# A change to a kernel

A Trainium2 kernel in raw Bass. Each change is traced through the code before it is run; then its result is given, and at the end why.

## The inputs

From the reference program:

~~~python
D_MODEL = 2048
BATCH = 1
SEQ = 256
DEPTH = 1
GRID_W = 64
CTX_LEN = 256
N_MOD = 6
RMS_EPS = 1e-6
RWKV_HEAD = 64
RWKV_DIM = D_MODEL
RWKV_HEADS = RWKV_DIM // RWKV_HEAD
N_DIR = 2
DECAY_LORA = 96
ICLR_LORA = 96
GATE_LORA = 256
LNX_EPS = 64e-5
GMLP_DIM = D_MODEL // 2
CHUNK = 128
GMLP_GROUPS = 8
GMLP_GROUP_CH = GMLP_DIM // GMLP_GROUPS
LN_EPS = 1e-5
D_FF = 5632
OFF_K = RWKV_DIM
OFF_V = 2 * RWKV_DIM
OFF_DEC = 3 * RWKV_DIM
OFF_ICLR = OFF_DEC + N_DIR * DECAY_LORA
OFF_GATE = OFF_ICLR + N_DIR * ICLR_LORA
RWKV_COLS = OFF_GATE + GATE_LORA
OFF_GATES = RWKV_COLS + 2 * GMLP_DIM
IN_COLS = OFF_GATES + 2 * D_MODEL
kernel_name = "hybrid_rwkv7_chunkmlp_convffn_dit_layer"
~~~

The reference program's inputs, by name, type and shape:

~~~text
x: float32 [1, 256, 2048]
c: float32 [1, 2048]
ctx: float32 [1, 256, 2048]
c_ctx: float32 [2048]
w_mod: float32 [1, 2048, 12288]
b_mod: float32 [1, 12288]
g_pre1: float32 [1, 2048]
g_post1: float32 [1, 2048]
g_pre2: float32 [1, 2048]
g_post2: float32 [1, 2048]
w_in: float32 [1, 2048, 12928]
conv_rwkv: float32 [1, 3, 6784]
w0: float32 [1, 2, 2048]
w_decay_up: float32 [1, 2, 96, 2048]
a0: float32 [1, 2, 2048]
w_iclr_up: float32 [1, 2, 96, 2048]
w_gate_up: float32 [1, 256, 2048]
k_k: float32 [1, 2048]
k_a: float32 [1, 2048]
r_k: float32 [1, 32, 64]
lnx_g: float32 [1, 2048]
lnx_b: float32 [1, 2048]
ln_v_g: float32 [1, 1024]
ln_v_b: float32 [1, 1024]
w_spatial: float32 [1, 8, 128, 128]
b_spatial: float32 [1, 8, 128]
w_proj_a: float32 [1, 2048, 2048]
w_proj_b: float32 [1, 1024, 2048]
w_out: float32 [1, 2048, 2048]
w_up: float32 [1, 2048, 11264]
conv_ffn: float32 [1, 3, 3, 11264]
w_down: float32 [1, 5632, 2048]
~~~

## The kernel

This version passes the check below. Parts that the changes do not touch are left out, as marked.

~~~python
from contextlib import ExitStack
import numpy as np
import concourse.bass as bass
from concourse import mybir
F32 = mybir.dt.float32
F32R = mybir.dt.float32r
ALU = mybir.AluOpType
ACT = mybir.ActivationFunctionType
P = 128
D = 2048
KT = D // P
T = 256
TT = 512
HEAD = 64
C = 64
NCH = TT // C
# ... lines 17 to 21 left out
FF = 5632
FT = FF // P
GRID = 64
ROWS = T // GRID
NMOD = 6 * KT
REG = KT * P
LEVELS = 6
DECAY_C = float(np.exp(-0.5))
# ... lines 30 to 36 stand in the diff
KK_MIN = 1e-24
LN_SHIFT = 20
PK, PR, PV, PW0, PA0, PKK, PKA, PRK, PLG, PLB, PHW0, PHA0, PHKA, POKA = 0, 3, 6, 9, 11, 13, 14, 15, 16, 17, 18, 20, 22, 23
NPAR = 18
NPARX = 24
PHASES = [("mod", (8, 8, 8, 8)), ("lora", (2, 2, 1, 1)), ("pair", (PAIRS, PAIRS, PAIRS, 4 * PAIRS)),
          ("gv", (2, 2, 2, 2)), ("gu", (2, 2, 2, 2)), ("merge", (KT,) * 4), ("out", (4,) * 4),
          ("up", (FT // 2,) * 4), ("down", (KT,) * 4)]
SPLIT = {"gu": 0, "merge": GG, "out": GG + 4 * KT, "up": GG + 5 * KT, "down": GG + 5 * KT + 2 * FT}
POOL_COLS = 4 * P
def width(phase, r):
    if phase == "down":
        return FT // 4 * P
# ... lines 50 to 57 left out
def layer_kernel(nc, io):
    ctx = ExitStack()
    with ctx:
        def sb(name, *shape):
            return ctx.enter_context(nc.sbuf_tensor(name, list(shape), F32))
        def bank(name):
            return ctx.enter_context(nc.psum_tensor(name, [P, 512], F32))
        def sem(name):
            return ctx.enter_context(nc.semaphore(name))
        at_ring = (nc.sbuf_base + 31) // 32 * 32
        ring = sb("ring", P, 4, REG)
        at_hT = nc.sbuf_base
        hT = sb("hT", P, KT, TT)
        at_arena = nc.sbuf_base
        arena = sb("arena", P, ARENA)
        def rounded(name, base, offset, *shape):
            return nc.alloc_sbuf_tensor_at(name, [P, *shape], F32R, offset=base + 4 * offset)
        ident = sb("ident", P, P)
        ones = sb("ones", P, P)
        blk = sb("blk", P, P)
        score_mask = sb("score_mask", P, 2, P)
        off_mask = sb("off_mask", P, 2, LEVELS, C)
        eye2 = sb("eye2", P, C)
        scan_mask = sb("scan_mask", P, TT)
        modT = sb("modT", P, NMOD, 2)
        bmod = sb("bmod", P, NMOD)
        gains = sb("gains", P, 4, KT)
        scal = sb("scal", P, 8)
        cvec = sb("cvec", P, KT, 2)
        csil = sb("csil", P, KT, 2)
        csilp = sb("csilp", P, KT, QUAD)
        part_sum = sb("part_sum", P, 2)
        params = sb("params", P, PAIRS, NPAR)
        paramx = sb("paramx", P, PAIRS, NPARX)
        par_a = sb("par_a", P, NPARX)
        par_ak = sb("par_ak", P, NPARX)
        par_v = sb("par_v", P, NPARX)
        par_vk = sb("par_vk", P, NPARX)
        par_vo = sb("par_vo", P, NPARX)
# ... lines 97 to 102 stand in the diff
            v = arena[:, top[0]:top[0] + n]
            top[0] += n
            assert top[0] <= ARENA, top
            if len(shape) == 1:
                return v
            names = "abcd"[:len(shape)]
            return v.rearrange("p (" + " ".join(names) + ") -> p " + " ".join(names),
                               **{k: s for k, s in zip(names, shape)})
        lora_act = view(4, TT)
        gate_act = view(2, T)
        lora_w = view(6, P)
        kx, rx, vx, kkx = view(TT), view(T), view(TT), view(TT)
        eN = [view(TT) for _ in range(2)]
        kk2, kkn = eN[0], eN[1]
        ew = [view(TT) for _ in range(2)]
        ea = [view(TT) for _ in range(2)]
        cumP = [view(TT) for _ in range(2)]
# ... lines 120 to 123 left out
        kdir = [view(TT) for _ in range(2)]
        X = [view(NCH, 2, C) for _ in range(2)]
        KRn = [view(NCH, 2, C) for _ in range(2)]
        KR = [view(NCH, 2, C) for _ in range(2)]
        SC = [[view(NCH, 2, C) for _ in range(2)] for _ in range(2)]
# ... lines 129 to 135 stand in the diff
        bon = view(T)
        yd = [view(T) for _ in range(2)]
        mod_sb = arena[:, top[0] - 2 * T:top[0]].rearrange("p (a b) -> p a b", b=P)
        rhs_sb = [view(C) for _ in range(2)]
        ST = [[view(HEAD) for _ in range(2)] for _ in range(2)]
        STw = [view(HEAD) for _ in range(2)]
        ra, rb, rc, yr_out = view(T), view(T), view(T), view(T)
        x_sq = arena[:, 8192:8192 + KT * TT].rearrange("p (a b) -> p a b", a=KT)
        def at(offset, *shape):
            top[0] = offset
            return view(*shape)
        xT = at(0, KT, T)
        yg_lo = at(GG * T, GG, T)
        w_hi = at(KT * T, 2, REG)
        FFA = KT * T + 2 * REG
        vg = at(FFA, 2, G)
# ... lines 152 to 157 left out
        ug = [view(T) for _ in range(2)]
        vcur = [view(2, P) for _ in range(2)]
        ssp = [view(T) for _ in range(2)]
        assert top[0] <= FFA + 2 * KT * T
        m_lo = at(FFA + KT * T, KT, T)
        sq = view(KT, T)
        yr = at(FFA + 3 * KT * T, KT, T)
        top[0] += KT * T
        sga, sgb = view(T), view(T)
# ... lines 167 to 175 stand in the diff
        mixT = hT[:, :, 0:T]
        x_out = w_hi.rearrange("p a b -> p (a b)").rearrange("p (a b) -> p a b", a=KT)
        h2_lo = hT[:, :, 0:T]
        w_hi_r = rounded("w_hi_r", at_arena, KT * T, 2, REG)
# ... lines 180 to 187 left out
        ff_hi_r = rounded("ff_hi_r", at_arena, FFA, FT, T)
        ff_lo_r = rounded("ff_lo_r", at_arena, FFA + FT * T, FT, T)
        hT_r = rounded("hT_r", at_hT, 0, KT, TT)
        h_lo_r = hT_r[:, :, T:TT]
        h2_lo_r, h2_hi_r = hT_r[:, :, 0:T], hT_r[:, :, T:TT]
# ... lines 193 to 196 left out
        Q = [bank(f"Q{n}") for n in range(4)]
        loaded = [sem(f"region{r}_loaded") for r in range(4)]
        used = [sem(f"region{r}_used") for r in range(4)]
        consts_ld = sem("consts_loaded")
        x_ld = sem("x_loaded")
        seen = sem("waits_seen")
# ... lines 203 to 241 left out
        yr_stored = sem("rwkv_out_stored")
        yr_free = sem("rwkv_out_buffer_free")
        yr_ld = sem("rwkv_out_reloaded")
        xt_sb = sem("token_major_copied")
# ... lines 246 to 251 stand in the diff
        zz_ps = [sem(f"inverse_z_done{d}") for d in range(2)]
        rhs_ps = [sem(f"rhs_done{d}") for d in range(2)]
        rhs_cp = [sem(f"rhs_copied{d}") for d in range(2)]
        u_ps = [sem(f"u_done{d}") for d in range(2)]
# ... lines 256 to 311 left out
        def chunks(v):
            return v.rearrange("p (c t) -> p c t", t=C)
        class Steps:
            def __init__(self, eng, s):
                self.eng, self.sem, self.base, self.n, self.seen = eng, s, 0, 0, 0
                self.fixed = 0
            def tick(self, ins):
                ins.then_inc(self.sem, 1)
                self.n += 1
                return self.n
            def need(self, n):
                if n > self.seen:
                    self.eng.wait_ge(self.sem, self.base + n)
                    self.seen = n
            def enter(self, i, per):
                self.fixed += self.n
                self.base = i * per + self.fixed
                self.n = self.seen = 0
                self.per = per
            def straight(self):
                self.fixed += self.n
                self.base = self.fixed
                self.n = self.seen = 0
            def leave(self, passes):
# ... lines 336 to 338 left out
                self.n = self.seen = 0
        def lora_cols(n):
            return TT if n < 4 else T
        def lora_tile(n):
            return lora_act[0:LORA, n] if n < 4 else gate_act[:, n - 4]
# ... lines 344 to 349 stand in the diff
            return v[:, :, None].to_broadcast([P, v.shape[-1], n])
        block = ctx.enter_context(nc.Block())
        @block.sync
        def _(sp):
            def load(r, phase, k, i, per, src):
                sp.wait_ge(used[r], i * per + (loads_before(phase)[r] + k + 1))
                n = src.shape[-1] if len(src.shape) == 2 else None
                p = src.shape[0]
                sp.dma_start(ring[0:p, r, 0:n], src).then_inc(loaded[r], 16)
            sp.dma_start(cvec[:], io["cvec"]).then_inc(consts_ld, 16)
            for t, name in ((ident, "ident"), (ones, "ones"), (blk, "blk"), (score_mask, "score_mask"),
                            (off_mask, "off_mask"), (eye2, "eye2"), (scan_mask, "scan_mask"), (bmod, "bmod"),
                            (gains, "gains"), (params, "params"), (conv_lora, "conv_lora"), (scal, "scal"),
                            (part_sum, "part_sum")):
                sp.dma_start(t[:], io[name]).then_inc(consts_ld, 16)
# ... lines 365 to 409 left out
            sp.dma_start(conv_all, io["conv_ffn"]).then_inc(cw_ld, 16)
# ... lines 411 to 434 left out
        def _(pe):
            mm = nc.tensor.matmul
# ... lines 437 to 440 left out
            def small():
                pe.sem_inc(seen, 1)
            for r in range(4):
                pe.sem_inc(used[r], 1)
            pe.sem_inc(proj_ps, 1)
            pe.sem_inc(pair_done, 1)
            pe.sem_inc(rs_rdy, 1)
            pe.sem_inc(kr_cp, 4)
            pe.sem_inc(yr_free, 1)
# ... lines 450 to 464 left out
            pe.wait_ge(consts_ld, 16 * NCONST)
            pe.wait_ge(csil_rdy, 1)
            pe.sem_inc(mod_cp, 1)
            pe.sem_inc(mod_rdy, 1)
            pe.sem_inc(mod_sum, 1)
            def mod_four(i):
# ... lines 471 to 474 left out
                pe.sem_inc(seen, 1)
# ... lines 476 to 498 left out
            pe.sem_inc(pb_free[0], 1)
            pe.sem_inc(pb_free[1], 1)
# ... lines 501 to 510 left out
            def item(p, n):
# ... lines 512 to 514 left out
                if n == SSQ:
                    pe.wait_ge(kksq_rdy, p + 1)
                    mm(PB[SSQ % 2][:, :], blk[:, :], kk2, start=True, stop=True).then_inc(proj_ps, 1)
# ... lines 518 to 521 left out
            def gv_part(h, bank, lo, hi):
                for x in range(lo, hi):
# ... lines 524 to 527 left out
                    last = mm(bank[n][:, :], hT[:, kt, n * P:(n + 1) * P], ring[:, r, (kt % 4) * 512:(kt % 4 + 1) * 512],
# ... lines 529 to 538 left out
            def body(i, more):
# ... lines 540 to 542 left out
                for ch in range(NCH):
                    for h in range(2):
                        hr = slice(64 * h, 64 * h + 64)
                        last = mm(CH[0][hr, ch * C:(ch + 1) * C], vx[:, ch * C:(ch + 1) * C], ident[:, hr],
# ... lines 547 to 549 left out
                mm(CH[1][:, 0:T], blk[:, :], rc, start=True, stop=True)
                for k in range(2):
                    last = mm(CH[1][:, T:2 * T], lora_w[:, 4 + k, :], gate_act[:, k], start=(k == 0), stop=(k == 1))
                last.then_inc(gb_ps, 1)
                pe.wait_ge(rs_rdy, i + 1)
                for d in range(2):
# ... lines 556 to 559 left out
                    for s in range(2):
                        for c in range(4):
                            for h in range(2):
                                rows = slice(64 * h, 64 * h + 64)
                                ch = 4 * s + c
                                if s == 0:
                                    last = mm(Q[h][:, c * P:(c + 1) * P], X[d][rows, ch], KRn[d][rows, ch],
                                              start=True, stop=True)
                                else:
                                    last = mm(Q[2 + h][:, c * C:(c + 1) * C], X[d][rows, ch], KRn[d][rows, ch, 0],
# ... lines 570 to 575 left out
                    for s in range(2):
                        pe.wait_ge(sc_sb, i * 4 + 2 * d + s + 1)
                        for c in range(4):
                            ch = 4 * s + c
                            last = nc.tensor.transpose(Q[2 * s + 1][:, c * P:(c + 1) * P], X[d][:, ch], ident[:, :])
                        last.then_inc(xt_ps, 1)
                    for ch in range(NCH):
                        for h in range(2):
                            rows, orow = slice(64 * h, 64 * h + 64), slice(64 - 64 * h, 128 - 64 * h)
                            last = mm(Q[0][orow, ch * C:(ch + 1) * C], KRn[d][rows, ch, 0], X[d][rows, ch, 1 - h],
# ... lines 586 to 588 left out
                        project(i + 1, 1, *((10, 12), (14, KT))[d])
                    else:
                        gv_part(0, PB, *((4, 6), (8, 10))[d])
                pe.wait_ge(xt_sb, i * 4 + 4)
# ... lines 593 to 606 stand in the diff
                        between(i + 1, 3 * lv)
                    else:
                        behind_last(3 * lv)
                    for d in range(2):
# ... lines 611 to 625 stand in the diff
                            region(3, "pair", lv - 1, i, 4)
                            mod_tile(3, CH[1], lv - 1)
                        if more >= 1:
                            between(i + 1, 3 * lv + 1 + d)
                        else:
                            behind_last(3 * lv + 1 + d)
# ... lines 632 to 634 left out
                for s in range(NCH):
                    if more >= 1 and 1 <= s <= 6:
                        project(i + 1, 2, s + 9, s + 10)
                    for d in range(2):
                        ch = chunk_at(d, s)
                        if s:
                            pe.wait_ge(st_sb[d], i * 7 + s)
                        else:
                            pe.wait_ge(z_rdy[d], i * LEVELS + LEVELS)
                        small()
                        for h in range(2):
                            rows, orow = slice(64 * h, 64 * h + 64), slice(64 - 64 * h, 128 - 64 * h)
                            last = mm(CH[d][orow, 0:C], SC[d][h][rows, ch, 0], VU[d][rows, ch, h],
                                      start=True, stop=(s == 0))
                            if s:
                                last = mm(CH[d][orow, 0:C], KR[d][rows, ch, 0], ST[d][s % 2][rows, :],
# ... lines 651 to 658 left out
                    for d in range(2):
                        ch = chunk_at(d, s)
                        pe.wait_ge(rhs_cp[d], i * NCH + s + 1)
                        small()
                        for h in range(2):
                            hr = slice(64 - 64 * h, 128 - 64 * h)
                            last = mm(CH[d][hr, C:2 * C], ZU[d][hr, ch], rhs_sb[d][hr, :], start=True, stop=True)
# ... lines 666 to 668 left out
                    for d in range(2):
                        ch = chunk_at(d, s)
                        for h in range(2):
                            pe.wait_ge(u_sb[d][h], i * NCH + s + 1)
                        if s < NCH - 1:
                            for h in range(2):
                                last = mm(CH[d][64 * h:64 * h + 64, 2 * C:3 * C], XT[d][:, ch, 64 * h:64 * h + 64],
                                          VU[d][:, ch, h], start=True, stop=True)
                            last.then_inc(st_ps[d], 1)
                    for d in range(2):
                        ch = chunk_at(d, s)
                        if s >= 4:
                            if s > 4:
                                pe.wait_ge(y_sb[d], i * 4 + s - 4)
                            for h in range(2):
                                rows = slice(64 * h, 64 * h + 64)
                                mm(Q[2 * d][rows, 0:C], VU[d][:, ch, h], SC[d][h][:, ch, 1], start=True, stop=False)
                            for h in range(2):
                                rows = slice(64 * h, 64 * h + 64)
                                last = mm(Q[2 * d][rows, 0:C], ST[d][s % 2][rows, :], KR[d][rows, ch, 1],
# ... lines 689 to 693 left out
                mm(Q[0][:, 0:T], blk[:, :], ra, start=True, stop=True).then_inc(mean_ps, 1)
# ... lines 695 to 697 left out
                mm(Q[1][:, 0:T], blk[:, :], rb, start=True, stop=True).then_inc(var_ps, 1)
# ... lines 699 to 721 left out
            pe.sem_inc(yg_rdy, 2)
            pe.sem_inc(gs_ps, 2)
# ... lines 724 to 740 left out
            pe.sem_inc(me_act, 2)
            pe.sem_inc(m_rdy, 1)
# ... lines 743 to 758 left out
            pe.sem_inc(o_sb, 4)
# ... lines 760 to 763 left out
            def out_four(i, first):
                for r in range(4):
# ... lines 766 to 772 left out
                    if r or not first:
                        pe.wait_ge(o_sb, i * 4 + r + 4)
                        add_square(sq[:, bass.ds(i * 4 + r - 1, 1), :].rearrange("p a b -> p (a b)"),
                                   first=first and r == 1)
# ... lines 777 to 784 left out
            pe.sem_inc(up_cv, 2)
            pe.sem_inc(ff_rdy, 2)
# ... lines 787 to 799 left out
            pe.sem_inc(dn_sb, 2)
            def down_two(i, first):
                for q in range(2):
                    pe.wait_ge(dn_sb, i * 2 + q + 1)
                    for r in range(4):
                        split_tile("down", i * 2 + q, r)
                        if first and q == 0:
                            pe.wait_ge(pool_lo, GG + KT + (r + 1) * (FT // 4))
# ... lines 808 to 820 left out
        def _(act):
# ... lines 822 to 830 left out
            act.wait_ge(consts_ld, 16 * NCONST)
# ... lines 832 to 857 left out
            def centre(p, n, par):
                product(n, "pair", 0, p, 1)
                c = (PK, PR, PV)[n]
                f((kx, rx, vx)[n], PB[SLOT[n] % 2][:, 0:T if n == 1 else TT], ACT.Identity, scale=par[:, c + 1:c + 2]).then_inc(cv_mid, 1)
# ... lines 862 to 890 left out
            def body(i, more):
# ... lines 892 to 895 left out
                for h in range(2):
                    hr = slice(64 * h, 64 * h + 64)
# ... lines 898 to 913 left out
                for s in range(NCH):
# ... lines 915 to 919 left out
                    if s >= 4:
                        for d in range(2):
                            ch = chunk_at(d, s)
                            act.wait_ge(y_ps[d], i * 4 + s - 3)
                            f(yd[d][:, ch * C:(ch + 1) * C], Q[2 * d][:, 0:C], ACT.Copy).then_inc(y_sb[d], 1)
# ... lines 925 to 995 left out
            def out_four(i):
                for r in range(4):
                    highs("out", i, r, 4, "up")
                    product(r, "out", 0, i, 1)
                    to = bass.ds(i * 4 + r, 1)
                    f(mixT[:, to, :].rearrange("p a b -> p (a b)"), four[r][:, 0:T], ACT.Copy)
                    f(sq[:, to, :].rearrange("p a b -> p (a b)"), four[r][:, 0:T], ACT.Square).then_inc(o_sb, 1)
# ... lines 1003 to 1017 left out
            def up_four(i, first=False):
# ... lines 1019 to 1021 left out
                for r in range(4):
# ... lines 1023 to 1027 left out
                    f(cv[r], four[r][:, 0:T], ACT.Identity, scale=convw_a[:, r, 4:5]).then_inc(up_mid, 1)
# ... lines 1029 to 1042 left out
            def down_one(i, q, last=False):
                for r in range(4):
                    if r < 2 or not last:
                        k, to = (q, r + 2) if r < 2 else (q + 1, r - 2)
                        act.wait_ge(loaded[to], i * 32 + 16 * (loads_before("down")[to] + k + 1))
                        act.wait_ge(used[r], i * 2 + (loads_before("down")[r] + q + 2))
                        f(w_hi_r[:, r % 2, 0:FT // 4 * P], ring[:, to, 0:FT // 4 * P], ACT.Copy).then_inc(hi_rdy, 1)
                product(3, "down", q, i, 2)
                f(mixT[:, bass.ds(i * 2 + q, 1), :].rearrange("p a b -> p (a b)"), Q[2 + q][:, 0:T], ACT.Copy)
                f(sqd[q], Q[2 + q][:, 0:T], ACT.Square).then_inc(dn_sb, 1)
# ... lines 1053 to 1059 left out
        def _(dve):
            V = Steps(dve, dve_step)
            tt, ts, stt = nc.vector.tensor_tensor, nc.vector.tensor_scalar, nc.vector.scalar_tensor_tensor
            def product(r, phase, k, i, per):
                dve.wait_ge(used[r], product_count(r, phase, k, i, per))
            def flow(*ins):
                for x in ins:
                    V.need(V.tick(x))
            dve.wait_ge(consts_ld, 16 * NCONST)
# ... lines 1069 to 1077 left out
            tt(csilp[:, :, 0:2], csil[:], cvec[:], ALU.mult).then_inc(csil_rdy, 1)
# ... lines 1079 to 1118 left out
            def times(out, x, y):
                return tt(out, chunks(x), chunks(y), ALU.mult)
            def inputs(p, n):
                if n == 0:
                    ts(kkx, kx, par(PKK), None, ALU.mult).then_inc(kk0_rdy, 1)
                if n in (1, 3):
                    d = n // 2
                    dve.wait_ge(pb_free[d], item_count(p, (W0, W1)[d]))
                    flow(ts(ew[d], ew[d], 0.5, 0.5, ALU.mult, ALU.add))
                    flow(nc.vector.tensor_tensor_scan(cumP[d], scan_mask[:, :], ew[d], 0.0, ALU.mult, ALU.add))
# ... lines 1129 to 1131 left out
                if n in (2, 4):
                    d = n // 2 - 1
                    tt(ew[d], cumP[d], ew[d], ALU.subtract).then_inc(cum_rdy, 1)
                    dve.wait_ge(pb_free[1 - d], item_count(p, (A0, A1)[d]))
                    m = V.tick(ts(kdir[d], ea[d], par(PHKA), par(POKA), ALU.mult, ALU.add))
                    V.tick(ts(ea[d], ea[d], 0.5, 0.5, ALU.mult, ALU.add))
                    V.need(m)
                    V.tick(tt(kdir[d], kdir[d], kx, ALU.mult))
                if n == 5:
                    V.need(V.n)
                    flow(tt(rc, kdir[0][:, 0:T], kdir[1][:, 0:T], ALU.add))
                    stt(rc, rc, par(PRK), rx, ALU.mult, ALU.mult).then_inc(rc_rdy, 1)
                    dve.wait_ge(kkr_rdy, p + 1)
                    tt(kkx, kkx, kkn, ALU.mult).then_inc(kk_rdy, 1)
                if n == 6:
                    dve.wait_ge(kk_rdy, p + 1)
                    V.tick(tt(ea[0], ea[0], kkx, ALU.mult))
                    V.tick(tt(ea[1], ea[1], kkx, ALU.mult))
                    dve.wait_ge(kr_cp, p * 4 + 4)
                if n in (7, 9):
                    d = n // 2 - 3
                    dve.wait_ge(exp_rdy, p * 2 + d + 1)
                    V.tick(times(KRn[d][:, :, 0], kkx, eEx[d]))
                    V.tick(times(KRn[d][:, 0:LCH, 1], rx, eIn[d][:, 0:T]))
                if n in (8, 9):
                    d = n - 8
                    V.need(V.n)
                    for h in range(2):
                        rows = slice(64 * h, 64 * h + 64)
                        V.tick(times(X[d][rows, :, h], kdir[d][rows, :], eN[d][rows, :]))
                        last = times(X[d][rows, :, 1 - h], ea[d][rows, :], eN[d][rows, :])
                        if h == 0:
                            V.tick(last)
                    last.then_inc(x_rdy, 1)
            def body(i, more):
# ... lines 1167 to 1170 left out
                V.tick(nc.vector.tensor_copy(wc[:], wcn[:]))
                dve.wait_ge(gb_ps, i + 1)
                tt(bon, CH[1][:, 0:T], vx[:, 0:T], ALU.mult).then_inc(bonv_rdy, 1)
                for d in range(2):
                    for s in range(2):
                        dve.wait_ge(sc_ps, i * 4 + 2 * d + s + 1)
                        for h in range(2):
                            if s == 0:
                                last = tt(SC[d][h][:, 0:LCH].rearrange("p c a t -> p c (a t)"),
                                          Q[h][:, :].rearrange("p (c n) -> p c n", c=LCH),
                                          wide(score_mask[:, d, :], LCH), ALU.mult)
                            else:
                                last = tt(SC[d][h][:, LCH:NCH, 0], chunks(Q[2 + h][:, 0:T]),
                                          wide(score_mask[:, d, 0:C], LCH), ALU.mult)
                            if h == 0:
# ... lines 1186 to 1216 stand in the diff
                for s in range(NCH):
                    dve.wait_ge(rhs_ps[0], i * NCH + s + 1)
                    nc.vector.tensor_copy(rhs_sb[0], CH[0][:, 0:C]).then_inc(rhs_cp[0], 1)
                    if s == 1:
# ... lines 1221 to 1224 left out
                    if 0 < s < NCH - 1:
                        for d in range(2):
                            dve.wait_ge(st_sb[d], i * 7 + s)
                            w = V.tick(ts(STw[d], ST[d][s % 2], decay[d], None, ALU.mult))
# ... lines 1229 to 1245 left out
                tt(ra, yd[0], yd[1], ALU.add).then_inc(ysum_rdy, 1)
# ... lines 1247 to 1252 left out
                flow(tt(ra, ra, rb, ALU.mult))
                flow(ts(ra, ra, par_vo[:, PLG:PLG + 1], par_vo[:, PLB:PLB + 1], ALU.mult, ALU.add))
                dve.wait_ge(bonv_rdy, i + 1)
                flow(tt(ra, ra, bon, ALU.add))
# ... lines 1257 to 1262 stand in the diff
            dve.wait_ge(pb_free[0], item_count(0, K_))
            dve.wait_ge(pb_free[1], item_count(0, R_))
            for n in range(10):
                inputs(0, n)
# ... lines 1267 to 1278 left out
            tt(h_lo_r, hT[:, :, 0:T], as_f32(h_hi_r[:, :, :]), ALU.subtract).then_inc(hl_rdy, 1)
            def low(phase, i, r):
                if phase == "merge" and r % 4 == 0:
# ... lines 1282 to 1284 left out
                    flow(nc.vector.tensor_copy(w_hi_r[:, 0, REG // 2:], ring[:, 0, REG // 2:]))
                dve.wait_ge(hi_rdy, split_count(phase, i, r))
                r, n = r % 4, width(phase, r % 4) - (POOL_COLS if phase == "up" else 0)
                tt(w_lo_r[:, r, 0:n], ring[:, r, 0:n], as_f32(w_hi_r[:, r % 2, 0:n]), ALU.subtract).then_inc(lo_rdy, 1)
# ... lines 1289 to 1297 left out
            for n in range(2):
                for h in range(2):
                    m = V.tick(nc.vector.bn_stats(bn[:, n, h, :], vg[:, n, h * 512:(h + 1) * 512]))
# ... lines 1301 to 1304 left out
            for n in range(2):
                flow(ts(vg[:, n], vg[:, n], mv[:, n, 0:1], vrs[:, n:n + 1], ALU.subtract, ALU.mult))
            dve.wait_ge(late_ld, 48)
            for i in range(2):
                for r in range(4):
                    to = slice((i * 4 + r) * P, (i * 4 + r + 1) * P)
                    dve.wait_ge(gs_ps, i * 4 + r + 1)
                    flow(tt(vcur[r % 2], vg[:, :, to], vrow[:, 0, to][:, None, :].to_broadcast([P, 2, P]), ALU.mult))
                    tt(vcur[r % 2], vcur[r % 2], vrow[:, 1, to][:, None, :].to_broadcast([P, 2, P]),
# ... lines 1314 to 1316 left out
                    flow(tt(ssp[r % 2].rearrange("p (a b) -> p a b", a=2),
                            CH[r % 2][:, 0:T].rearrange("p (a b) -> p a b", a=2),
                            bsp[:, i * 4 + r:i * 4 + r + 1, :].to_broadcast([P, 2, P]), ALU.add))
                    dve.wait_ge(gu_act, i * 4 + r + 1)
                    tt(yg_lo[:, i * 4 + r, :], ssp[r % 2], ug[r % 2], ALU.mult).then_inc(yg_rdy, 1)
                    if (i, r) == (0, 1):
                        dve.wait_ge(yrh_rdy, 1)
                        tt(yr_lo_r[:, :, :], yr, as_f32(yr_hi_r[:, :, :]), ALU.subtract).then_inc(yrl_rdy, 1)
            def merge_four(i):
                for r in range(4):
                    lows("merge", i, r, KT, "out")
                    if r >= 2:
# ... lines 1329 to 1331 left out
                        m = V.tick(tt(o, g, Q[r][:, 0:T], ALU.mult))
                V.need(m)
                tt(m_lo[:, bass.ds(i, 1), :].rearrange("p a b -> p (a b)"), mta, mtb, ALU.add).then_inc(m_rdy, 1)
# ... lines 1335 to 1345 left out
            def normed_residual(n, gain, at, out, done):
# ... lines 1347 to 1349 left out
                for kt in range(KT + 1):
                    if kt < KT:
                        m[kt] = V.tick(stt(mixT[:, kt, :], mixT[:, kt, :], gcol[:, kt, 0:1], rstd[:, 0:T], ALU.mult, ALU.mult))
                    if kt:
                        V.need(m[kt - 1])
                        tt(out[:, kt - 1, :], xT[:, kt - 1, :], mixT[:, kt - 1, :], ALU.add).then_inc(done, 1)
# ... lines 1356 to 1359 left out
            for kt in range(KT + 2):
                if kt < KT:
                    stt(h2_lo[:, kt, :], xT[:, kt, :], gcol[:, kt, 1:2], rstd[:, 0:T], ALU.mult, ALU.mult).then_inc(h2_raw, 1)
                if kt >= 2:
                    dve.wait_ge(h2h_rdy, kt - 1)
                    stt(h2_lo_r[:, kt - 2], h2_lo[:, kt - 2], modT[:, 3 * KT + kt - 2, 0:1], as_f32(h2_hi_r[:, kt - 2]),
                        ALU.add, ALU.subtract).then_inc(h_rdy, 1)
# ... lines 1367 to 1369 left out
            def taps(i, j, half, prev):
                if half == 0:
                    dve.wait_ge(up_mid, i * 4 + 2 * j + 2)
                for n in range(4 * half, 4 * half + 4):
                    a, b = side[n]
                    for q in range(2):
                        r = 2 * j + q
                        orow, irow = slice(max(0, -a), ROWS - max(0, a)), slice(max(0, a), ROWS - max(0, -a))
                        ocol, icol = slice(max(0, -b), GRID - max(0, b)), slice(max(0, b), GRID - max(0, -b))
# ... lines 1379 to 1381 left out
                        last = stt(grid(cv[r])[:, orow, ocol], grid(four[r][:, 0:T])[:, irow, icol],
                                   convw_v[:, r, w:w + 1], grid(cv[r])[:, orow, ocol], ALU.mult, ALU.add)
                        if (n, q) != (7, 1):
                            prev[q] = V.tick(last)
# ... lines 1386 to 1388 left out
            def gated(i, j):
                dve.wait_ge(up_act, i * 2 + j + 1)
                tt(ff_lo[:, bass.ds(i * 2 + j, 1), :].rearrange("p a b -> p (a b)"), sil[j], cv[2 * j + 1],
                   ALU.mult).then_inc(ff_rdy, 1)
            def up_four(i, carry):
# ... lines 1394 to 1396 left out
                lows("up", i, 0, FT // 2, "down")
                if carry is not None:
                    dve.wait_ge(up_cv, i * 2 + 2)
                V.need(V.tick(nc.vector.tensor_copy(convw_v, conv_all[:, bass.ds(i, 1)].rearrange("p a m n -> p (a m) n"))))
                prev = taps(i, 0, 0, [0, 0])
                lows("up", i, 1, FT // 2, "down")
# ... lines 1403 to 1405 left out
                lows("up", i, 2, FT // 2, "down")
                prev = taps(i, 1, 0, [0, 0])
                lows("up", i, 3, FT // 2, "down")
# ... lines 1409 to 1414 left out
            with dve.Fori(1, FT // 2 - 1) as i:
                V.enter(i - 1, 31)
                up_four(i, [0, 0])
            V.leave(FT // 2 - 2)
            prev = up_four(FT // 2 - 1, [0, 0])
            taps(FT // 2 - 1, 1, 1, prev)
            gated(FT // 2 - 1, 1)
            def low_down(i, k):
                dve.wait_ge(hi_rdy, i * 8 + (SPLIT["down"] + k + 3))
                r, n = (k + 2) % 4, FT // 4 * P
                tt(w_lo_r[:, r, 0:n], ring[:, r, 0:n], as_f32(w_hi_r[:, r % 2, 0:n]), ALU.subtract).then_inc(lo_rdy, 1)
            with dve.Fori(0, KT // 2 - 1) as i:
                for k in range(8):
                    low_down(i, k)
            for k in range(6):
                low_down(KT // 2 - 1, k)
            normed_residual(4, 3, 5 * KT, x_out, out_rdy)
        @block.gpsimd
# ... lines 1433 to 1438 stand in the diff
                    nc.gpsimd.tensor_copy(KR[d][:, 0:LCH], KRn[d][:, 0:LCH]).then_inc(kr_cp, 1)
                    nc.gpsimd.tensor_copy(KR[d][:, LCH:NCH, 0], KRn[d][:, LCH:NCH, 0]).then_inc(kr_cp, 1)
                pool.wait_ge(vt_sb, i + 1)
                pool.wait_ge(kr_cp, i * 4 + 8)
                pool.sem_inc(seen, 1)
# ... lines 1444 to 1446 left out
                pool.sem_inc(seen, 1)
                pool.dma_start(io["yr"][:, bass.ds(i, 1), :].rearrange("p a b -> p (a b)"), yr_out).then_inc(yr_stored, 16)
                pool.wait_ge(yr_stored, i * 16 + 16)
                pool.sem_inc(yr_free, 1)
            def split(ready, count, lo, hi_r, lo_r, i, n):
                lo, hi_r, lo_r = (one(v, i) for v in (lo, hi_r, lo_r))
                pool.wait_ge(ready, count)
                pool.sem_inc(seen, 1)
                nc.gpsimd.tensor_copy(hi_r, lo).then_inc(pool_hi, 1)
                pool.wait_ge(pool_hi, n)
                pool.sem_inc(seen, 1)
                nc.gpsimd.tensor_tensor(lo_r, lo, as_f32(hi_r), ALU.subtract).then_inc(pool_lo, 1)
# ... lines 1459 to 1464 left out
            def up_four(i, first):
                for r in range(4):
                    pool.wait_ge(hi_rdy, split_count("up", i, r))
                    pool.sem_inc(seen, 1)
                    nc.gpsimd.tensor_tensor(w_lo_r[:, r, REG - POOL_COLS:], ring[:, r, REG - POOL_COLS:],
                                            as_f32(w_hi_r[:, r % 2, REG - POOL_COLS:]), ALU.subtract).then_inc(up_lo, 1)
                    if r % 2 and not first:
# ... lines 1472 to 1475 left out
            with pool.Fori(1, FT // 2) as i:
                up_four(i, False)
            ff_split(FT - 2)
            ff_split(FT - 1)
def tiles(w):
    k, n = w.shape
    return w.reshape(k // P, P, n // P, P).transpose(2, 1, 0, 3).reshape(n // P, P, -1)
def columns(v):
    v = v.reshape(v.shape[:-1] + (-1, P))
    return np.moveaxis(v, -1, 0)
def masks():
    s, t = np.arange(C)[:, None], np.arange(C)[None, :]
    two = lambda m: np.concatenate([m, m], axis=0)
    score = np.stack([np.concatenate([two(s < t), two(s <= t)], 1), np.concatenate([two(s > t), two(s >= t)], 1)], 1)
    off = np.zeros((P, 2, LEVELS, C), bool)
    for lv in range(LEVELS):
        b = 1 << lv
        near = (s // (2 * b) == t // (2 * b)) & (s // b != t // b)
        off[:, 0, lv] = two(near & (s < t))
        off[:, 1, lv] = two(near & (s > t))
    scan = np.ones((P, TT), bool)
    scan[:, ::C] = False
    return {"score_mask": score, "off_mask": off, "eye2": two(s == t), "scan_mask": scan,
            "part_sum": np.eye(QUAD)[np.arange(P) % QUAD][:, :2], "ident": np.eye(P), "ones": np.ones((P, P)),
            "blk": np.kron(np.eye(2), np.ones((HEAD, HEAD)))}
def host_layout(a):
# ... lines 1502 to 1509 left out
    t["xT_all"] = x.T.reshape(KT, P, TT).transpose(1, 0, 2)
# ... lines 1511 to 1541 left out
    u = tiles(a["w_up"][0]).reshape(2, FT, P, REG)
    t["w_up"] = u.transpose(1, 0, 2, 3).reshape(2 * FT, P, REG)
    cf = a["conv_ffn"][0].reshape(9, 2, FT // 2, 2, P)
    t["conv_ffn"] = cf.transpose(4, 2, 3, 1, 0).reshape(P, FT // 2, 4, 9)
    dn = a["w_down"][0].reshape(4, FT // 4, P, KT, P)
    t["w_down"] = dn.transpose(3, 0, 2, 1, 4).reshape(4 * KT, P, -1)
    scal = np.zeros((P, 8))
    scal[:, :4] = [RMS_EPS, LN_EPS, LNX_EPS, 0.5 * LN_SHIFT * np.log(2.0)]
    t["scal"] = scal
    t.update(masks())
    return {k: np.ascontiguousarray(v, dtype=np.float32) for k, v in t.items()}
# ... lines 1553 to 1559 stand in the diff
    io["yr"] = nc.dram_tensor("yr_scratch", (P, KT, T), F32).ap()
    layer_kernel(nc, io)
    r = run_bass_kernel_spmd(nc, [{k + "_dram": v for k, v in arrays.items()}], core_ids=[0])
    out = r.results[0]["out_dram"]
    return out.transpose(1, 0, 2).reshape(D, T).T.reshape(1, T, D)
~~~

## The check

Each version is built for the chip and then run in the instruction-level simulator with its race detector on. The run must end, and the outputs must be finite and agree with the reference within bounds. A version can fail by a data race, a semaphore race, a deadlock, NaN or inf, wrong values, a read of memory that it has not written, or a refusal by the build. The simulator fills memory that was never written with NaN and refuses most reads of bytes that still belong to an earlier tile.

## Change 1, to the kernel above

~~~diff
--- before.py
+++ after.py
@@ -30,7 +30,7 @@
 NCONST = 14
 QUAD = P // 4
 BODY_STEPS = 65
-ARENA = 32100
+ARENA = 30720
 RMS_EPS = 1e-6
 LNX_EPS = 64e-5
 LN_EPS = 1e-5
@@ -97,6 +97,11 @@
         conv_lora = sb("conv_lora", P, 6, 3)
         rstd = sb("rstd", P, TT)
         gcol = sb("gcol", P, KT, 2)
+        tuz = sb("tuz", P, 2 * (LEVELS - 2) * TT + 2 * T)
+        def tuz_view(n, *shape):
+            d, lv = n // LEVELS, n % LEVELS
+            at = d * (LEVELS - 2) * TT + lv * TT if lv < LEVELS - 2 else 2 * (LEVELS - 2) * TT + d * T
+            return tuz[:, at:at + shape[0] * shape[1]].rearrange("p (a b) -> p a b", a=shape[0])
         top = [0]
         def view(*shape):
             n = int(np.prod(shape))
@@ -129,7 +134,9 @@
         NL = [view(NCH, C) for _ in range(2)]
         ZU = [view(NCH, C) for _ in range(2)]
         ZL = [view(NCH, C) for _ in range(2)]
-        TU = [view(NCH, C) for _ in range(2)]
+        TU = [[tuz_view(d * LEVELS + lv, NCH, C) for lv in range(LEVELS - 2)] + [tuz_view(d * LEVELS + LEVELS - 2, NCH, C // 2)]
+              for d in range(2)]
+        tu_last = [TU[d][LEVELS - 2] for d in range(2)]
         XT = [view(NCH, P) for _ in range(2)]
         VU = [view(NCH, 2, C) for _ in range(2)]
         gT = view(T)
@@ -167,9 +174,9 @@
         mta, mtb = view(T), view(T)
         assert top[0] <= FFA + 2 * FT * T
         ff_lo = at(FFA + FT * T, FT, T)
-        conv_all = view(FT // 2, 4, 9)
-        convw_a, convw_v = view(4, 9), view(4, 9)
-        sqd = [view(T) for _ in range(2)]
+        conv_all = tuz[:, 0:36 * FT // 2].rearrange("p (a b c) -> p a b c", b=4, c=9)
+        convw_a, convw_v = (tuz[:, 1024 + 36 * n:1060 + 36 * n].rearrange("p (a b) -> p a b", a=4) for n in range(2))
+        sqd = [tuz[:, 1100 + n * T:1100 + (n + 1) * T] for n in range(2)]
         off_flat = off_mask[:].rearrange("p a b c -> p (a b c)")
         cv = [off_flat[:, n * T:(n + 1) * T] for n in range(3)] + [scan_mask[:, 0:T]]
         sil = [scan_mask[:, T:2 * T], score_mask[:].rearrange("p a b -> p (a b)")]
@@ -246,6 +253,7 @@
         vt_ps = sem("v_token_major_done")
         vt_sb = sem("v_token_major_copied")
         vt_all = sem("v_token_major_both")
+        eye_rdy = sem("inverse_unit_columns_ready")
         z_rdy = [sem(f"inverse_ready{d}") for d in range(2)]
         tu_ps = [sem(f"inverse_t_done{d}") for d in range(2)]
         tu_sb = [sem(f"inverse_t_masked{d}") for d in range(2)]
@@ -344,6 +352,15 @@
         four = [PB[0], PB[1], CH[0], CH[1]]
         def chunk_at(d, s):
             return (s + 4) % NCH if d == 0 else NCH - 1 - s
+        def part(v, b, odd):
+            names = "p n two b" if len(v.shape) == 2 else "p c n two b"
+            w = v.rearrange(("p " if len(v.shape) == 2 else "p c ") + "(n two b) -> " + names, two=2, b=b)
+            return w[:, :, odd, :] if len(v.shape) == 2 else w[:, :, :, odd, :]
+        def packed(v, b):
+            return v[:, 0:T].rearrange("p (c n b) -> p c n b", c=NCH, b=b)
+        def spread(v, b):
+            return v[:, None, :, :].to_broadcast([v.shape[0], NCH, C // 2 // b, b])
+        U_ODD, L_ODD = (1, 0), (0, 1)
         def wide(v, n):
             return v[:, None, :].to_broadcast([P, n, v.shape[-1]])
         def deep(v, n):
@@ -593,14 +610,17 @@
                 pe.wait_ge(nl_sb, i * 2 + 2)
                 pe.wait_ge(bonv_rdy, i + 1)
                 pe.wait_ge(g_rdy, i + 1)
+                pe.wait_ge(eye_rdy, i * 4 + 4)
                 for lv in range(LEVELS - 1):
+                    b = 2 << lv
                     for d in range(2):
                         pe.wait_ge(z_rdy[d], i * LEVELS + lv + 1)
                         small()
                         for ch in range(NCH):
+                            to = slice(ch * C // 2, (ch + 1) * C // 2)
                             for h in range(2):
                                 hr = slice(64 - 64 * h, 128 - 64 * h)
-                                last = mm(Q[2 * d][hr, ch * C:(ch + 1) * C], NL[d][hr, ch], ZU[d][hr, ch],
+                                last = mm(Q[2 * d][hr, to], NL[d][hr, ch], part(ZU[d][hr, ch], b, U_ODD[d]),
                                           start=True, stop=True)
                         last.then_inc(tu_ps[d], 1)
                     if more >= 1:
@@ -611,15 +631,18 @@
                         pe.wait_ge(tu_sb[d], i * (LEVELS - 1) + lv + 1)
                         small()
                         for ch in range(NCH):
+                            to = slice(ch * C // 2, (ch + 1) * C // 2)
                             for h in range(2):
                                 hr = slice(64 - 64 * h, 128 - 64 * h)
-                                last = mm(Q[2 * d + 1][hr, ch * C:(ch + 1) * C], ZL[d][hr, ch], TU[d][hr, ch],
-                                          start=True, stop=True)
+                                t = TU[d][lv][hr, ch]
+                                last = mm(Q[2 * d + 1][hr, to], ZL[d][hr, ch],
+                                          part(t, b, U_ODD[d]) if lv < LEVELS - 2 else t, start=True, stop=True)
                         if lv < LEVELS - 2:
                             for ch in range(NCH):
+                                to = slice(ch * C // 2, (ch + 1) * C // 2)
                                 for h in range(2):
                                     hr = slice(64 - 64 * h, 128 - 64 * h)
-                                    last = mm(Q[2 * d][hr, ch * C:(ch + 1) * C], TU[d][hr, ch], ZL[d][hr, ch],
+                                    last = mm(Q[2 * d][hr, to], TU[d][lv][hr, ch], part(ZL[d][hr, ch], b, L_ODD[d]),
                                               start=True, stop=True)
                         last.then_inc(zz_ps[d], 1)
                         if lv and d == 1:
@@ -1186,31 +1209,39 @@
                                 V.tick(last)
                         last.then_inc(sc_sb, 1)
                     dve.wait_ge(sc_sb, i * 4 + 2 * d + 2)
+                    first = tu_last[d].rearrange("p c (n b) -> p c n b", b=1)
                     for h in range(2):
                         hr = slice(64 - 64 * h, 128 - 64 * h)
-                        m = V.tick(tt(TU[d][hr], SC[d][h][hr, :, 0],
-                                      off_mask[hr, d, 0, :][:, None, :].to_broadcast([64, NCH, C]), ALU.mult))
+                        m = V.tick(tt(first[hr], part(SC[d][h][hr, :, 0], 1, U_ODD[d]),
+                                      spread(part(off_mask[hr, d, 0, :], 1, U_ODD[d]), 1), ALU.mult))
                     V.need(m)
-                    flow(tt(ZU[d], wide(eye2[:, :], NCH), TU[d], ALU.subtract))
+                    flow(tt(part(ZU[d], 1, U_ODD[d]), spread(part(eye2[:, :], 1, U_ODD[d]), 1), first, ALU.subtract))
                     dve.wait_ge(nl_ps, i * 2 + d + 1)
                     tt(NL[d], chunks(Q[0][:, :]), wide(score_mask[:, 1 - d, 0:C], NCH), ALU.mult).then_inc(nl_sb, 1)
                     dve.wait_ge(nl_sb, i * 2 + d + 1)
-                    flow(tt(TU[d], NL[d], wide(off_mask[:, 1 - d, 0, :], NCH), ALU.mult))
-                    tt(ZL[d], wide(eye2[:, :], NCH), TU[d], ALU.subtract).then_inc(z_rdy[d], 1)
+                    flow(tt(first, part(NL[d], 1, L_ODD[d]), spread(part(off_mask[:, 1 - d, 0, :], 1, L_ODD[d]), 1), ALU.mult))
+                    tt(part(ZL[d], 1, L_ODD[d]), spread(part(eye2[:, :], 1, L_ODD[d]), 1), first,
+                       ALU.subtract).then_inc(z_rdy[d], 1)
                 if more >= 1:
                     outer(i + 1, 1, par_v)
+                dve.wait_ge(eye_rdy, i * 4 + 4)
                 for lv in range(LEVELS - 1):
+                    b = 2 << lv
                     for d in range(2):
                         dve.wait_ge(tu_ps[d], i * (LEVELS - 1) + lv + 1)
-                        tt(TU[d], chunks(Q[2 * d][:, :]), wide(off_mask[:, d, lv + 1, :], NCH), ALU.mult).then_inc(tu_sb[d], 1)
+                        to = part(TU[d][lv], b, U_ODD[d]) if lv < LEVELS - 2 else packed(tu_last[d].rearrange("p c t -> p (c t)"), b)
+                        tt(to, packed(Q[2 * d], b), spread(part(off_mask[:, d, lv + 1, :], b, U_ODD[d]), b),
+                           ALU.mult).then_inc(tu_sb[d], 1)
                     if more >= 1:
                         inputs(i + 1, 2 * lv)
                     for d in range(2):
                         dve.wait_ge(zz_ps[d], i * (LEVELS - 1) + lv + 1)
-                        last = tt(ZU[d], ZU[d], chunks(Q[2 * d + 1][:, :]), ALU.subtract)
+                        z = part(ZU[d], b, U_ODD[d])
+                        last = tt(z, z, packed(Q[2 * d + 1], b), ALU.subtract)
                         if lv < LEVELS - 2:
                             V.tick(last)
-                            last = tt(ZL[d], ZL[d], chunks(Q[2 * d][:, :]), ALU.subtract)
+                            z = part(ZL[d], b, L_ODD[d])
+                            last = tt(z, z, packed(Q[2 * d], b), ALU.subtract)
                         last.then_inc(z_rdy[d], 1)
                     if more >= 1:
                         inputs(i + 1, 2 * lv + 1)
@@ -1257,6 +1288,7 @@
                 dve.wait_ge(g_rdy, i + 1)
                 dve.wait_ge(yr_free, i + 1)
                 tt(yr_out, ra, gT, ALU.mult).then_inc(pair_done, 1)
+            flow(nc.vector.memset(tuz[:], 0.0))
             fetch(par_v, 0)
             outer(0, 0, par_v)
             outer(0, 1, par_v)
@@ -1433,6 +1465,10 @@
         def _(pool):
             with pool.Fori(0, PAIRS) as i:
                 pool.wait_ge(pair_done, i + 1)
+                pool.sem_inc(seen, 1)
+                for d in range(2):
+                    for z, odd in ((ZU[d], L_ODD[d]), (ZL[d], U_ODD[d])):
+                        nc.gpsimd.tensor_copy(part(z, 1, odd), spread(part(eye2[:, :], 1, odd), 1)).then_inc(eye_rdy, 1)
                 pool.wait_ge(x_rdy, i * 2 + 2)
                 pool.sem_inc(seen, 1)
                 for d in range(2):
@@ -1553,7 +1589,7 @@
 def kernel(**inputs):
     import concourse.bacc as bacc
     from concourse.bass_utils import run_bass_kernel_spmd
-    nc = bacc.Bacc("TRN2", target_bir_lowering=False, num_devices=1)
+    nc = bacc.Bacc("TRN2", target_bir_lowering=False, num_devices=1, dynamic_dma_scratch_size=2048)
     arrays = host_layout({k: np.asarray(v) for k, v in inputs.items()})
     io = {k: nc.dram_tensor(k + "_dram", v.shape, F32, kind="ExternalInput").ap() for k, v in arrays.items()}
     io["outT"] = nc.dram_tensor("out_dram", (P, KT, T), F32, kind="ExternalOutput").ap()
~~~

### Trace

1. Hunks in order.
   - `ARENA` goes from 32100 to 30720.
   - `tuz` is a new SBUF tensor, with `tuz_view`.
   - `TU` becomes four full buffers per direction plus a packed `tu_last`.
   - `conv_all`, `convw_a`, `convw_v` and `sqd` move from the arena into `tuz`.
   - Semaphore `eye_rdy` is new. `part`, `packed`, `spread`, `U_ODD` and `L_ODD` are new.
   - PE: half-width products in `Q[0..3]`, and a wait on `eye_rdy`.
   - DVE: half-width masks and subtractions into `ZU`, `ZL` and `TU`, a wait on `eye_rdy`, and a memset of `tuz`.
   - Pool: four copies from `eye2` into `ZU` and `ZL`, each incrementing `eye_rdy`.
   - `dynamic_dma_scratch_size=2048`.

2. Space. Bytes per partition: ring 32768, hT 32768, arena 122880, sum 188416. ident, ones and blk 1536; score_mask 1024; off_mask 3072; eye2 256; scan_mask 2048: 196352. modT 768, bmod 384, gains 256, scal 32, cvec and csil 256, csilp 2048, part_sum 8: 200104. params 1152, paramx 1536, the five `par_` tensors 480, conv_lora 72, rstd 2048, gcol 128: 205520. `tuz` is 2·4·512+512 = 4608 floats, 18432 B: 223952. The active size is 229376; less 2048 of scratch it is 227328. About 3.3 KiB remain before padding, if the argument counts bytes per partition. The old total of 211040 fitted under 212992 with the same base and nearly the same padding, so this fits too.

3. Arena limit. FFA = 4096+4096 = 8192. `ff_lo` starts at 8192+11264 = 19456 and ends at 30720, exactly the limit. The printed pair-phase views sum to 30208 without TU, which leaves 512 floats for the left-out lines 120 to 123. Those lines decide the assert and are not shown.

4. `tuz` views. d=0 levels start at 0, 512, 1024 and 1536, d=1 at 2048 to 3584, and the last ones at 4096 and 4352. Nothing overlaps. `conv_all` takes 0:792, the two convw take 1024:1096, and `sqd` takes 1100:1612, all disjoint. Does the conv load hit live TU? Its wait is left out. Its old home at arena 30720 to 31512 overlapped the late pair buffers, which live past the inverse, so a wait that protected those also comes after TU.

5. Are the unwritten halves of `TU[d][lv]` defined? PE uses the whole `TU[d][lv][hr, ch]` as stationary operand. `flow(nc.vector.memset(tuz[:], 0.0))` runs before the pair work, and each level rewrites only its own half of its own buffer, so zeros persist. The memset counts through `fixed`. The ticks inside `body` keep their number, so `BODY_STEPS` 65 stands.

6. Algebra. For lv=0, b=2: `off_mask` level 1 has blocks of 2. For d=0 the pair s<t lies in odd column blocks, and `U_ODD[0]=1`; d=1 gives 0. ZL uses mask 1-d and `L_ODD`, consistently. lv=2 gives b=8, n=4; lv=4 gives b=32, n=1 and uses packed `tu_last`. At the start b=1, and the subtraction covers the odd part. The complement is unit columns: Pool writes `(ZU[d], L_ODD[d]), (ZL[d], U_ODD[d])`, the right halves.

7. Operands. `part` of `[P,8,64]` gives partition plus three free dims, and `spread` matches with a zero step; the vector form carries three 3-D patterns. PE writes 32 columns per chunk, 8·32 = 256, inside one bank, and `packed` reads 0:256. Multi-dim moving operands already appear with `KRn[d][rows, ch]`. In the level loop each DVE read of Q waits on `tu_ps` or `zz_ps`, and PE rewrites `Q[2*d]` only after `tu_sb` or, at the next level, `z_rdy`.

8. `eye_rdy` counts. Pool adds 4 per pass; PE and DVE wait for i·4+4: 4, 32 at i=7, 64 at i=15. All increments come from Pool, and all four are needed for each threshold. Pool enters pass i only after `pair_done` i+1. For i≥1 that is DVE's last act of pair i-1, behind PE's reads of ZU and ZL. No cycle: Pool's copies need nothing of pair i.

9. Are Pool and DVE both writing ZU at once a conflict? DVE writes the odd half before waiting on `eye_rdy`. The element sets are complementary 4-byte words, so no byte is shared. PE and DVE wait on `eye_rdy` before they use the whole.

10. Who writes `eye2` before Pool's first read? SP issues `sp.dma_start(t[:], io[name]).then_inc(consts_ld, 16)`, with `eye2` the seventh transfer. PE, ACT and DVE each contain `wait_ge(consts_ld, 16 * NCONST)`. Pool's program is contiguous in the diff: `def _(pool):`, `with pool.Fori(0, PAIRS) as i:`, `pool.wait_ge(pair_done, i + 1)`, then the new copies. It has no wait on `consts_ld`. Does `pair_done` carry it for i=0? The first unit comes from `pe.sem_inc(pair_done, 1)`, among the initial increments next to `pe.sem_inc(used[r], 1)`. The PE line `pe.wait_ge(consts_ld, 16 * NCONST)` stands after those. The later `pair_done` units come from DVE at pair ends. So at i=0 Pool passes with value 1 almost at once. The old Pool code was safe because its first data access followed `wait_ge(x_rdy, ...)`, which comes from DVE after the constants.

11. Could anything else order it? The added `pool.sem_inc(seen, 1)` is an increment, not a wait. The Trainium skill's DMA page says only the full completion increment shows that data has landed, and Pool observes none. The transfer takes about 2 µs while PE's few increments take far less. Pool's four copies therefore read `eye2` while its DMA write is outstanding. PE lines 437 to 440 are left out, but an earlier constants wait there would make the printed one pointless.

12. Other Pool hazards at i=0: ZU and ZL lie above about 20480 in the arena, beyond `x_sq` (8192 to 16384), so no printed early user overlaps. The one Pool DMA per pair moves 128 short rows and waits for `yr_stored`, so little scratch is in use.

13. Weighing. The certain fault is the unordered pair in pass 0: SP's DMA write of `eye2` against Pool's `tensor_copy` read of it. It stands on every schedule, and the race detector is expected to name it. The same access may instead surface first as a read of unwritten bytes, since Pool is likely early. The arena assert in step 3 is only possible. The forecast is a data race on `eye2`.

Verdict before the run: it fails with a data race (chance of passing: 8 in 100).

### Result

The version read memory that it had not written, or went out of bounds.

~~~text
RuntimeError: Attempt to read data for sbuf tensor eye2 (id: 14) accessed memory that's uninitialized
~~~

## Trying a fix

Steps 10 and 11 found this. The message's `eye2` (id 14) is the source of the `tensor_copy` that Pool issues in pass 0, with no wait on `consts_ld`. Pool needs its own wait for `16 * NCONST`, once before the loop; `eye2` is its only constant operand printed.

~~~diff
--- before.py
+++ after.py
@@ -1464,4 +1464,5 @@
         @block.gpsimd
         def _(pool):
+            pool.wait_ge(consts_ld, 16 * NCONST)
             with pool.Fori(0, PAIRS) as i:
                 pool.wait_ge(pair_done, i + 1)
~~~

The 14 constant transfers each add 16, so the wait for 224 can pass only when all have landed, `eye2` included. SP issues them without needing Pool, so no cycle arises, and the `eye_rdy` counts stay as they are. What remains is a fault the stop hid: Pool and DVE writing interleaved columns of `ZU` or `ZL`, or reuse of `tuz` behind left-out waits. Neither shows in the printed code, so a pass is likely. Chance of passing: 82 in 100.

The patched version passed the check.

The run confirms that Pool's wait for 224 removes the refused read and that nothing it hid fails the check; it was not run on a chip. The patch cures the fault. A smaller count would not do, since the 14 transfers share one semaphore and part of its count names no transfer. Pool's first copies give up any overlap with the constant loads. No other printed place needs mending.

## Why change 1 failed

The rule comes from the check: the simulator refuses most reads of bytes that were never written, this `tensor_copy`'s among them. The printed old Pool code read no constant, so it needed no wait of its own for them; its first data access came behind `x_rdy`.

A chip has no such refusal. Nothing there orders the copy after the DMA either, so stale bytes could become the unit columns of pair 0 (not run).

The trace in hindsight. Steps 10 and 11 reach the cause. Step 13 ranks the outcomes wrongly: "It stands on every schedule, and the race detector is expected to name it." The pair is unordered, but the forecast assumed that the race report precedes the check on unwritten bytes, which step 13 itself names only as an alternative.

Step 10 had already found that Pool passes almost at once at i=0, while `eye2` is the seventh transfer that SP issues. With that the read comes before any write of `eye2`, so a read of unwritten memory should have ranked above a data race.

Step 6's "the subtraction covers the odd part" and step 9's "DVE writes the odd half" hold for `ZU[0]` and `ZL[1]`; for `ZU[1]` and `ZL[0]` it is the even half. The conclusion of both, that Pool writes the complement, stands.

The byte total in step 2 (223952 against 227328) and the arena end in step 3 (30720) recount correctly. The build got past the assert that step 3 left open, and the patched version passed.

To carry over. When a change gives an engine its first read of a DMA-loaded constant, check that this engine's waits imply the load's full completion count, and trace a primed semaphore back to who primes it. If the read comes well before the first write, forecast a read of unwritten memory ahead of a race.
